# A change to a kernel

A Trainium2 kernel in raw Bass. Each change is traced through the code before it is run; then its result is given, and at the end why.

## The inputs

From the reference program:

~~~python
D_MODEL = 1024
BATCH = 1
SEQ = 256
DEPTH = 2
N_MEM = 256
EPS = 1e-6
NEG = -1e30
NSA_HEAD_DIM = 64
NSA_HEADS = (D_MODEL // 2) // NSA_HEAD_DIM
NSA_KV_GROUPS = 2
NSA_Q_WIDTH = NSA_HEADS * NSA_HEAD_DIM
NSA_KV_WIDTH = NSA_KV_GROUPS * NSA_HEAD_DIM
L_CMP = 32
D_CMP = 16
CMP_HIDDEN = 2 * NSA_HEAD_DIM
L_SLC = 64
N_SLC_SEL = 16
WINDOW = 512
Q_BLOCK = 128
FORCE_BONUS = 1.0e3
SGU_WIDTH = D_MODEL // 4
SGU_GROUPS = 4
SGU_CHUNK = 128
POOL_WIDTH = D_MODEL // 4
POOL_WINDOWS = (2, 4, 8, 16)
N_BRANCH = 3
IN_SPLITS = (NSA_Q_WIDTH, 6 * NSA_KV_WIDTH, 3 * NSA_HEADS, 2 * SGU_WIDTH, POOL_WIDTH, N_BRANCH * D_MODEL)
IN_WIDTH = NSA_Q_WIDTH + 6 * NSA_KV_WIDTH + 3 * NSA_HEADS + 2 * SGU_WIDTH + POOL_WIDTH + N_BRANCH * D_MODEL
XA_HEADS = 4
XA_HEAD_DIM = 128
XA_WIDTH = XA_HEADS * XA_HEAD_DIM
PEER_HEADS = 8
PEER_KEYS = 128
PEER_EXPERTS = PEER_KEYS * PEER_KEYS
PEER_QDIM = 128
PEER_TOPK = 16
PEER_BLOCK = 128
kernel_name = "hybrid_nsa_sgu_pool_peer_block"
~~~

The reference program's inputs, by name, type and shape:

~~~text
x: float32 [1, 256, 1024]
mem: float32 [1, 256, 1024]
mix_norm: float32 [2, 1024]
w_in: float32 [2, 1024, 5144]
nsa_q_norm: float32 [2, 64]
nsa_k_norm: float32 [2, 3, 64]
cmp_pe: float32 [2, 2, 32, 64]
cmp_w1: float32 [2, 2, 32, 64, 128]
cmp_w2: float32 [2, 2, 128, 64]
sgu_ln_g: float32 [2, 256]
sgu_ln_b: float32 [2, 256]
sgu_w: float32 [2, 4, 128, 128]
sgu_b: float32 [2, 4, 128]
pool_w: float32 [2, 4, 64, 64]
pool_scale: float32 [2, 256]
lift_a: float32 [2, 512, 1024]
lift_b: float32 [2, 256, 1024]
lift_c: float32 [2, 256, 1024]
w_out: float32 [2, 1024, 1024]
xa_norm: float32 [2, 1024]
mem_norm: float32 [2, 1024]
xa_wq: float32 [2, 1024, 512]
xa_wk: float32 [2, 1024, 512]
xa_wv: float32 [2, 1024, 512]
xa_q_norm: float32 [2, 128]
xa_k_norm: float32 [2, 128]
xa_wo: float32 [2, 512, 1024]
ffn_norm: float32 [2, 1024]
peer_wq: float32 [2, 1024, 1024]
peer_keys1: float32 [2, 128, 64]
peer_keys2: float32 [2, 128, 64]
peer_u: float32 [2, 16384, 1024]
peer_v: float32 [2, 16384, 1024]
~~~

## The kernel

This version passes the check below. Parts that the changes do not touch are left out, as marked.

~~~python
from contextlib import ExitStack
import numpy as np
import concourse.bass as bass
from concourse import mybir
F32 = mybir.dt.float32
F32R = mybir.dt.float32r
BF16 = mybir.dt.bfloat16
U32 = mybir.dt.uint32
ALU = mybir.AluOpType
ACT = mybir.ActivationFunctionType
AX = mybir.AxisListType
P = 128
DEPTH, D, S, MEM = 2, 1024, 256, 256
EPS, NEG = 1e-6, -1e30
HEADS, DK, KVG = 8, 64, 2
# ... lines 16 to 19 left out
SGU_W, SGU_G, POOL_W = 256, 4, 256
# ... lines 21 to 23 left out
T = S // P
KD = D // P
COL = 512
# ... lines 27 to 42 left out
ORDER = [(b, k) for b in BLOCKS for k in range(pieces_of(b))]
# ... lines 44 to 50 left out
ORDER[_at:_at + KD] = [(f"xo{n}", k) for n, k in ((0, 0), (1, 0), (0, 1), (1, 1), (0, 2), (0, 3), (1, 2), (1, 3))]
# ... lines 52 to 55 left out
LAST = {b: i + 1 for i, (b, _) in enumerate(ORDER)}
FIRST = {b: i for i, (b, _) in reversed(list(enumerate(ORDER)))}
XQ_DONE = (ORDER.index(("xq", 3)) + 1, LAST["xq"])
# ... lines 59 to 65 stand in the diff
GROUP = 4
UNITS = [(t, g, q) for g in range(KVG) for t in range(T) for q in range(GROUP)]
USES += [("s0", 0), ("s1", 1)]
for _u in range(len(UNITS)):
    USES += [(f"p_T{_u}", 2)]
    if _u + 2 < len(UNITS):
        USES += [(f"s{_u + 2}", _u % 2)]
# ... lines 73 to 83 stand in the diff
G_STEPS = S // G_TOK
HALF = KEYS // 2
# ... lines 86 to 97 left out
C_MIX, C_XA, C_FFN, C_MEM = 0, 8, 16, 24
C_QN, C_KN, C_XQN, C_XKN, C_PSC, C_SB, C_END = 32, 33, 36, 37, 38, 40, 44
# ... lines 100 to 126 left out
def trunk(nc, x, mem, stream, cols, parb, parr, lnrow, zgw, consts, pm, tril, out):
    ctx = ExitStack()
    with ctx:
# ... lines 130 to 136 left out
        X = sb("X", [P, T, D])
        h_rows = sb("h_rows", [P, KD, 2, S], F32R)
        h_hi, h_lo = h_rows[:, :, 0, :], h_rows[:, :, 1, :]
# ... lines 140 to 142 left out
        col = sb("col", [P, C_END])
# ... lines 144 to 159 left out
        memx, xn, junk = (region(n, T * D, T, D) for n in ("memx", "xn", "junk"))
        mk, mv, zq, sg, ot, tmp = (region(n, T * 512, T, 512) for n in ("mk", "mv", "zq", "sg", "o", "tmp"))
# ... lines 162 to 184 left out
        ob, vn = (region(n, T * SGU_W, T, SGU_W) for n in ("ob", "vn"))
        dT = region("dT", 512, 2, S)
        yT = region("yT", 512, 2, S)
# ... lines 188 to 195 left out
        merged = region("merged", T * D, T, D)
# ... lines 197 to 211 left out
        def rows_of(tag, kt):
            return (h2_hi, h2_lo) if tag in SECOND and kt < KD // 2 else (h_hi, h_lo)
# ... lines 214 to 256 left out
        acc = ctx.enter_context(nc.psum_tensor("acc", [P, 4, COL], F32))
# ... lines 258 to 273 left out
        PER = dict(
            layer_free=2, half_free=1,
# ... lines 276 to 282 stand in the diff
            sgw_ready=1, ln_mean=1, ln_sqrt=1, vn_ready=1, ob_ready=1,
# ... lines 284 to 296 left out
        turn, seen = {}, [0] * 4
# ... lines 298 to 310 left out
        def bank(name):
            return aux[:, turn[name][0], :]
        class Engine:
# ... lines 314 to 317 left out
            def wait(self, name, k=None):
                s = sig[name]
                self.e.wait_ge(s.sem, self.value(s, s.per if k is None else k))
# ... lines 321 to 323 left out
            def wait_drained(self, use):
                b, j = turn[use]
                self.e.wait_ge(drained[b].sem, self.value(drained[b], j + 1))
# ... lines 327 to 333 left out
            def wait_pieces(self, n):
                self.e.wait_ge(used, self.layer * PIECES + (SLOTS + n))
            def settle(self):
                self.e.sem_inc(settled, 1)
            def step(self, ins, name=None, drains=None, block=None):
                if drains is not None:
                    b, j = turn[drains]
                    ins.then_inc(drained[b].sem, 1)
                    drained[b].sent += 1
                    self.wait_drained(drains)
                elif block is not None:
                    s = sig[f"acc_free{PARITY[block]}"]
                    ins.then_inc(s.sem, 1)
                    s.sent += 1
                    self.wait_block(block)
                elif name is not None:
                    s = sig[name]
                    ins.then_inc(s.sem, 1)
                    s.sent += 1
                    self.e.wait_ge(s.sem, self.value(s, s.sent))
                else:
                    self.n += 1
                    ins.then_inc(self.own, 1)
                    self.e.wait_ge(self.own, self.n)
# ... lines 358 to 368 left out
        def _(sp):
# ... lines 370 to 384 left out
            for t in range(T):
                for i, dh in enumerate((1, 0)):
                    sp.wait_ge(rows_final, 2 * t + i + 1)
                    cs = slice(dh * COL, (dh + 1) * COL)
                    sp.dma_start(out[t * P:(t + 1) * P, cs], X[:, t, cs]).then_inc(out_done, 16)
            sp.wait_ge(out_done, 2 * T * 16)
        @block.gpsimd
        def _(pool):
            pool.sem_inc(lo_ready, HELD)
            for layer in range(DEPTH):
                for first, end in ((0, SHARED), (SHARED, PIECES)):
                    with pool.Fori(0, (end - first) // HELD) as i:
                        for k in range(HELD):
# ... lines 398 to 404 left out
                            nc.gpsimd.tensor_tensor(w_lo[:, k % SLOTS, :], raw[:, k // PER_CHUNK, k % PER_CHUNK, :],
                                                    w_hi[:, k % SLOTS, :].bitcast(F32), ALU.subtract).then_inc(lo_ready, 1)
        @block.scalar
        def _(act):
            def load_memory(a, at):
                act.dma_start(memx, mem.rearrange("(t p) d -> p t d", p=P)).then_inc(sig["mem_in"].sem, 16)
                act.dma_start(col[:], cols[at].rearrange("o p c -> p (o c)")).then_inc(sig["mem_in"].sem, 16)
            def memory_hi(a, i):
                a.wait_filled(f"mem_T{i}")
                src = bank(f"mem_T{i}").rearrange("p (k t) -> p k t", t=S)
                for k in range(2):
                    kt = 2 * i + k
                    a.step(nc.scalar.activation(h_hi[:, kt, :], src[:, k, :], ACT.Copy,
                                                scale=col[:, C_MEM + kt:C_MEM + kt + 1]), "mem_hi" if k else None)
# ... lines 419 to 422 left out
            act.dma_start(col[:], cols[0:1].rearrange("o p c -> p (o c)")).then_inc(mem_first, 16)
# ... lines 424 to 426 left out
            def hi_piece(k, turn_value, free_value):
                act.wait_ge(chunk_in[(k // PER_CHUNK) % RAW], turn_value)
                act.wait_ge(used, free_value)
                nc.scalar.activation(w_hi[:, k % SLOTS, :], raw[:, (k // PER_CHUNK) % RAW, k % PER_CHUNK, :],
                                     ACT.Copy).then_inc(hi_ready, 1)
            hi_piece(0, 16, 1)
            first.wait_filled("mem_T0")
            act.dma_start(X[:], x.rearrange("(t p) d -> p t d", p=P)).then_inc(x_in, 16)
# ... lines 435 to 444 left out
            for layer in range(DEPTH):
# ... lines 446 to 451 left out
                def hi(n, late=False):
                    for _ in range(n):
                        k = done[0]
                        hi_piece(k, layer * TURNS + (k // PER_TURN + 1) * 16, layer * PIECES + (k + 1))
                        done[0] += 1
                        for m in range(5):
                            if done[0] == LAST[f"z_m{m}"] + SLOTS:
                                due.append(m)
                                if not late:
                                    read_gates(due.pop())
                def read_gates(m):
                    b = f"z_m{m}"
                    a.wait_pieces(LAST[b])
# ... lines 465 to 477 stand in the diff
                                                    accum_out=xsq[:, 2 * n + t:2 * n + t + 1]),
# ... lines 479 to 492 left out
                for name, size, src in (("zgw", 256, zgw), ("w1", 4256, parb), ("sgw", 896, parr)):
                    act.dma_start(big[:, OFF[name]:OFF[name] + size],
                                  src[bass.ds(layer, 1)].rearrange("o p c -> p (o c)")).then_inc(params, 16)
# ... lines 496 to 499 left out
                act.dma_start(region("tril", 256), tril).then_inc(params, 16)
# ... lines 501 to 514 stand in the diff
                root(ssh, "qk_mean", "qk_sqrt")
                hi(5)
# ... lines 517 to 521 left out
                a.step(nc.scalar.activation(zg_parts, bank("zg_p")[:, 0:S], ACT.Copy), drains="zg_p")
# ... lines 523 to 529 left out
                a.step(nc.scalar.activation(hid_parts, bank("hid_p")[:, 0:CMP_HID], ACT.Copy), drains="hid_p")
                a.wait_filled("hid")
                a.step(nc.scalar.activation(hidT[:, :, :, 0:N_CMP], bank("hid")[:, 0:64].rearrange(
                    "p (c g n) -> p c g n", c=2, g=2)[:, :, :, 0:N_CMP], ACT.Gelu_apprx_tanh), drains="hid")
                a.wait_filled("zg")
                a.step(nc.scalar.activation(ng, bank("zg")[:, 0:48].rearrange("p (t c) -> p t c", t=T), ACT.Tanh,
                                            scale=0.5),
                       drains="zg")
# ... lines 538 to 542 left out
                for u, (t, g, q) in enumerate(UNITS):
                    w = P * (t + 1)
                    a.wait("s_ready", u + 1)
                    for br in range(2):
                        at = GROUP * br + q
                        a.step(nc.scalar.activation(sring[:, u % 2, br, 0:w], sring[:, u % 2, br, 0:w], ACT.Exp,
                                                    bias=nmx[:, u % 2, br:br + 1],
                                                    accum_out=sums[:, (u // GROUP) % 2, at:at + 1]),
                               "p_exp" if br == 1 else None)
                    if due:
                        read_gates(due.pop())
                    if u == 0:
                        a.wait("cs_ready")
# ... lines 556 to 579 stand in the diff
                    half_squares(n)
# ... lines 581 to 588 left out
                def x_exps(u):
                    a.wait("xs_ready", u + 1)
                    for t in range(T):
                        rows = bank(f"xs{u}")[:, t * MEM:(t + 1) * MEM]
# ... lines 593 to 595 left out
                def x_probs(u):
                    use = f"xp_T{u}"
                    a.wait_filled(use)
                    a.step(nc.scalar.activation(xpT[:, u], bank(use).rearrange("p (n s) -> p n s", n=4), ACT.Copy), drains=use)
# ... lines 600 to 607 left out
                x_exps(0)
                x_square(1)
# ... lines 610 to 628 stand in the diff
                    half_squares(n)
                    hi((3, 2)[n])
# ... lines 631 to 643 stand in the diff
                    at = slice(key, key + 1) if isinstance(i, int) else bass.ds(i * 4 + key, 1)
                    return experts[:, at, :].rearrange("p o t -> p (o t)")
                def key_out(i, key):
                    if in_halves(key):
                        per_body = 4 if key >= HALF else len(SUMMED)
                        act.wait_ge(sig["u_sum"].sem, layer * SUMS + i * per_body + sums_before(key + 1))
                        rows = key_rows(i, key)
                    else:
                        act.wait_ge(used, layer * PIECES + i * 8 + (PROJ + SLOTS + 2 * (key + 1)))
                        rows = acc[:, key % 4, 0:S]
                    nc.scalar.activation(key_rows(i, key), rows, ACT.Gelu_apprx_tanh).then_inc(sig["u_out"].sem, 1)
                def key_hi(i, key):
                    if key >= 2:
                        act.wait_ge(used, layer * PIECES + i * 8 + (SLOTS + PROJ + U_PIECES + 2 * (key - 1)))
                    nc.scalar.activation(eg[:, key % 2, 0, :], key_rows(i, key), ACT.Copy).then_inc(sig["eg_hi"].sem, 1)
# ... lines 659 to 734 left out
        def _(pe_):
# ... lines 736 to 741 left out
            def memory_T(e, i, start=False):
                if not start or i >= 2:
                    e.wait("mem_in")
                e.wait_bank_free(f"mem_T{i}")
# ... lines 746 to 756 left out
            for layer in range(DEPTH):
# ... lines 758 to 761 left out
                def fill(ins, use):
                    b, _ = turn[use]
                    ins.then_inc(filled[b].sem, 1)
                    filled[b].sent += 1
                def transposes(use, sources, waited=False):
                    if not waited:
                        e.wait_bank_free(use)
                    at = 0
                    for src in sources:
                        rows = src.shape[0]
# ... lines 772 to 791 stand in the diff
                        wk = slice(h * P, (h + 1) * P)
                        pe_.matmul(dst, w_hi[:, slot, wk], r_hi, start=first and h % 2 == 0, stop=False, skip_group_check=True)
                        pe_.matmul(dst, w_hi[:, slot, wk], r_lo, start=False, stop=False, skip_group_check=True)
                        ins = pe_.matmul(dst, w_lo[:, slot, wk], r_hi, start=False, stop=last, skip_group_check=True)
                    return ins
                def x_query_piece(at, slot, k0, first, last):
                    for i in range(2):
                        r_hi, r_lo = h_hi[:, k0 + i, :], h_lo[:, k0 + i, :]
                        for h in range(2):
                            dst = acc[:, at, h * S:(h + 1) * S]
# ... lines 802 to 806 left out
                def take(n):
                    for _ in range(n):
                        b, k = ORDER[done[0]]
                        first, last = done[0] == FIRST[b], done[0] == LAST[b] - 1
                        if first:
                            i = BLOCKS.index(b)
                            s = sig[f"acc_free{PARITY[b]}"]
                            pe_.wait_ge(s.sem, s.value(layer, i // 2))
                        pe_.wait_ge(lo_ready, layer * PIECES + (HELD + done[0] + 1))
                        slot = done[0] % SLOTS
# ... lines 817 to 822 stand in the diff
                        elif tag == "fu":
                            ins = query_piece(PARITY[b] * 2, slot, r_hi[:, kt, :], r_lo[:, kt, :], first, last)
                        for t in range(T if tag not in ("fu", "xa") else 0):
                            dst = acc[:, PARITY[b] * 2 + t, :]
                            ts = slice(t * P, (t + 1) * P)
                            pe_.matmul(dst, r_hi[:, kt, ts], w_hi[:, slot, :], start=first, stop=False)
                            pe_.matmul(dst, r_hi[:, kt, ts], w_lo[:, slot, :], start=False, stop=False)
                            ins = pe_.matmul(dst, r_lo[:, kt, ts], w_hi[:, slot, :], start=False, stop=last)
                        ins.then_inc(used, 1)
                        done[0] += 1
                for n in range(T):
                    if n == 0:
                        e.wait("half_free", 0)
                    else:
# ... lines 837 to 844 stand in the diff
                take(8)
# ... lines 846 to 848 left out
                take(8)
# ... lines 850 to 867 left out
                e.wait("q_twice")
# ... lines 869 to 949 left out
                for t in range(T):
                    for h in range(8):
# ... lines 952 to 955 left out
                        if t == T - 1 and h >= 6:
# ... lines 957 to 963 stand in the diff
                    if u + 2 < len(UNITS):
                        scores(u + 2)
                    take(1)
# ... lines 967 to 970 left out
                    for br in range(2):
# ... lines 972 to 980 left out
                    if u in (2, 3):
                        e.wait_drained("pc_T")
                        e.wait_drained("cmp_v")
                        e.wait_bank_free(f"oc{u - 2}")
# ... lines 985 to 999 stand in the diff
                    for t in range(T):
# ... lines 1001 to 1035 left out
                take(1)
                xvalues(1)
                take(3)
                xprobs(2)
                xprobs(3)
                xvalues(2)
                xvalues(3)
# ... lines 1043 to 1053 stand in the diff
                    dst = acc[:, q % 4, 0:S]
                    pe_.matmul(dst, wh, h_hi[:, kt, :], start=(kt == 0), stop=False)
                    pe_.matmul(dst, wh, h_lo[:, kt, :], start=False, stop=False)
                    return pe_.matmul(dst, w_lo[:, r % SLOTS, wk * P:(wk + 1) * P], h_hi[:, kt, :],
                                      start=False, stop=(kt == KD - 1))
                def key_both(r, kt):
                    q, wk = r // 2, kt % 4
# ... lines 1061 to 1068 left out
                def first_keys(k0, n=2):
                    for r in range(2 * k0, 2 * (k0 + n)):
# ... lines 1071 to 1073 left out
                        for k in range(4):
                            kt = (r % 2) * 4 + k
# ... lines 1076 to 1080 left out
                e.wait_block("pq1")
# ... lines 1082 to 1127 left out
                def value_piece(i, k0, r, start=False, stop=False):
# ... lines 1129 to 1133 left out
                    for t in range(T):
                        ts = slice(t * P, (t + 1) * P)
                        dst = acc[:, 2 * dh + t, :]
# ... lines 1137 to 1158 left out
                def last_pieces():
                    pe_.wait_ge(sig["eg_ready"].sem, layer * KEYS + KEYS)
                    pe_.wait_ge(lo_ready, layer * PIECES + (HELD + PROJ + U_PIECES + 2 * KEYS))
                    for t in range(T):
                        ts = slice(t * P, (t + 1) * P)
                        for dh, slot in ((1, 6 % SLOTS), (0, 7 % SLOTS)):
                            dst = acc[:, 2 * dh + t, :]
# ... lines 1166 to 1175 left out
        def _(dve):
# ... lines 1177 to 1184 left out
            def memory_lo(d, i):
                d.wait("mem_hi", i + 1)
                src = bank(f"mem_T{i}").rearrange("p (k t) -> p k t", t=S)
                for k in range(2):
                    kt = 2 * i + k
                    ins = V.scalar_tensor_tensor(out=h_lo[:, kt, :], in0=src[:, k, :], scalar=col[:, C_MEM + kt:C_MEM + kt + 1],
                                                 in1=h_hi[:, kt, :].bitcast(F32), op0=ALU.mult, op1=ALU.subtract)
                    if k:
                        d.step(ins, drains=f"mem_T{i}")
# ... lines 1194 to 1214 left out
            for layer in range(DEPTH):
                marks = counts()
                d = Engine(dve, layer, dve_step)
# ... lines 1218 to 1239 stand in the diff
                    for t in range(T):
                        d.step(V.tensor_scalar(dst[:, t, :], src[:, t, :], v[:, t:t + 1], None, ALU.mult),
                               name if t == T - 1 else None)
                def read_block(b, dsts, scale=None):
                    d.wait_pieces(LAST[b])
                    n = len(dsts)
                    for i, (t, c0, c1, dst) in enumerate(dsts):
                        src = acc[:, PARITY[b] * 2 + t, c0:c1]
# ... lines 1248 to 1255 left out
                rows_norm(ssx, X, xn, "xn_ready")
# ... lines 1257 to 1259 left out
                d.step(V.memset(hidT, 0.0))
# ... lines 1261 to 1275 stand in the diff
                d.step(V.tensor_tensor(mkh, mkh, ssh[:, 0:8].unsqueeze(2).broadcast_to((P, 8, XD)), ALU.mult), "mk_n")
# ... lines 1277 to 1281 left out
                for i in range(2):
                    d.wait_filled(f"mk_T{i}")
                    d.step(V.tensor_scalar(mkT[:, 2 * i:2 * i + 2, :], bank(f"mk_T{i}").rearrange("p (h m) -> p h m", h=2),
                                           col[:, C_XKN:C_XKN + 1], col[:, C_XQN:C_XQN + 1], ALU.mult, ALU.mult),
                           drains=f"mk_T{i}")
                for t in range(T):
                    src = zkv[:, t, 0:2, :].rearrange("p c (g d) -> p (c g) d", g=2).unsqueeze(2).broadcast_to((P, 4, 2, DK))
# ... lines 1289 to 1303 left out
                for c in range(2):
                    use = f"raw_T{c}"
                    d.wait_filled(use)
                    rows = bank(use).rearrange("p (g n l r) -> p g l n r", g=KVG, l=8, r=2)
                    for lh in range(2):
                        for r in range(2):
# ... lines 1310 to 1314 left out
                            if lh and r:
                                d.step(ins, drains=use)
# ... lines 1317 to 1322 left out
                for t in range(T):
                    for br in range(2):
                        r = ssh[:, 16 + 4 * br + 2 * t:18 + 4 * br + 2 * t].unsqueeze(2).unsqueeze(3).broadcast_to((P, 2, 2, DK))
                        src = zkv[:, t, 2 + 2 * br, :].rearrange("p (g c) -> p g c", g=2).unsqueeze(2).broadcast_to((P, 2, 2, DK))
# ... lines 1327 to 1336 left out
                for br in range(2):
# ... lines 1338 to 1340 left out
                    gain = col[:, C_KN + 1 + br:C_KN + 2 + br]
                    src = v[:, 0].rearrange("p (c j) -> p c j", c=2)
# ... lines 1343 to 1345 left out
                    d.step(V.tensor_scalar(k_late[:, br].rearrange("p c j -> p (c j)"), v[:, 1], gain, None, ALU.mult), drains=use)
                def query_rows(i):
                    use = f"q_T{i}"
                    d.wait_filled(use)
                    d.step(V.tensor_scalar(q_rows[:, 2 * i:2 * i + 2, :], bank(use).rearrange("p (h s) -> p h s", h=2),
                                           col[:, C_QN:C_QN + 1], None, ALU.mult), drains=use)
                def group_queries(n):
                    g, t = n // T, n % T
                    src = q_rows[:, GROUP * g:GROUP * (g + 1), t * P:(t + 1) * P]
                    dst, low = q_parts[:, t], slice(DK, P)
# ... lines 1356 to 1372 left out
                for t in range(T):
                    use = f"pool_d{t}"
                    d.wait_filled(use)
                    d.step(V.tensor_copy(dT[:, :, t * P:(t + 1) * P], bank(use)[:, 0:S].rearrange("p (m s) -> p m s", m=2)),
                           drains=use)
# ... lines 1378 to 1396 left out
                for t in range(T):
                    for g in range(SGU_G):
# ... lines 1399 to 1402 left out
                        if t == T - 1 and g == SGU_G - 1:
                            d.step(ins, drains="mixed")
# ... lines 1405 to 1409 left out
                for m in range(2):
                    ins = V.tensor_scalar(yT[:, m, :], bank("pool_y")[:, m * S:(m + 1) * S],
                                          col[:, C_PSC + m:C_PSC + m + 1], None, ALU.mult)
                    if m:
                        d.step(ins, drains="pool_y")
# ... lines 1415 to 1417 left out
                d.step(V.tensor_scalar(kc_rows[:, :, 0:N_CMP], bank("kc_T")[:, 0:32].rearrange("p (g n) -> p g n", g=2)[:, :, 0:N_CMP],
                                       col[:, C_KN:C_KN + 1], None, ALU.mult), drains="kc_T")
                def unit_scores(u):
# ... lines 1421 to 1424 left out
                    d.step(stt(sring[:, u % 2, :, 0:w], bank(use)[:, 0:2 * w].rearrange("p (h s) -> p h s", h=2), DK ** -0.5,
                               mask, ALU.mult, ALU.add), drains=use)
                    d.step(V.tensor_reduce(nmx[:, u % 2, :], sring[:, u % 2, :, 0:w], AX.X, ALU.max, negate=True), "s_ready")
                unit_scores(0)
                for n in range(2):
                    d.wait_filled(f"cmp_s{n}")
                    for t in range(T):
                        ins = stt(sc[:, t, n:8:2, :], bank(f"cmp_s{n}")[:, t * 64:(t + 1) * 64].rearrange("p (h n) -> p h n", h=4),
                                  DK ** -0.5, cneg[:, t, :].unsqueeze(1).broadcast_to((P, 4, 16)), ALU.mult, ALU.add)
                        if t:
                            d.step(ins, drains=f"cmp_s{n}")
# ... lines 1436 to 1441 left out
                def combine(use, shares, weights, dst):
# ... lines 1443 to 1446 left out
                    d.step(V.tensor_tensor(dst.rearrange("p (h c) -> p h c", h=8), bank(use).rearrange("p (h c) -> p h c", h=8),
                                           coef.unsqueeze(2).broadcast_to((P, 8, DK)), ALU.mult), drains=use)
                def combine_group(n, done):
# ... lines 1450 to 1452 left out
                    dst = ot[:, t, g * GROUP * DK:(g + 1) * GROUP * DK]
# ... lines 1454 to 1457 left out
                for u, (t, g, q) in enumerate(UNITS):
# ... lines 1459 to 1461 left out
                    d.step(V.tensor_copy(pT[:, u % 2, 0:n, :], bank(use)[:, 0:n * P].rearrange("p (n s) -> p n s", n=n)), drains=use)
# ... lines 1463 to 1468 left out
                    if u == 0:
                        d.wait("cs_exp")
                        d.step(V.tensor_tensor(sc, sc, cone.unsqueeze(2).broadcast_to((P, 2, 8, 16)), ALU.mult))
                        d.step(V.tensor_reduce(cmx, scf, AX.X, ALU.add))
                        d.step(V.tensor_scalar(cmx, cmx, 1e-30, None, ALU.max), "pc_ready")
                    if u == 1:
                        d.wait_filled("pc_T")
                        d.step(V.tensor_copy(pcT, bank("pc_T")[:, 0:256].rearrange("p (t s) -> p t s", t=2)), drains="pc_T")
# ... lines 1477 to 1484 stand in the diff
                d.wait_block("z_m5")
                def gate(branch, n):
# ... lines 1487 to 1489 left out
                    for t in range(T):
                        dst = merged[:, t, n * COL:(n + 1) * COL] if branch == 1 else tmp[:, t, :]
                        d.step(stt(dst, gates[:, t, gs], 1.0, acc[:, PARITY[b] * 2 + t, :], ALU.add, ALU.mult),
                               block=b if t else None)
                def merge(n, done=None):
                    cs = slice(n * COL, (n + 1) * COL)
# ... lines 1496 to 1515 stand in the diff
                        v = X[:, t, n * COL:(n + 1) * COL]
                        d.step(V.tensor_tensor(v, v, acc[:, PARITY[b] * 2 + t, :], ALU.add), block=b if t else None)
# ... lines 1518 to 1525 stand in the diff
                d.step(V.tensor_scalar(ssx, ssx, XD * EPS / D, XD * EPS * EPS, ALU.mult, ALU.add), "x_mean")
# ... lines 1527 to 1536 left out
                def x_scale(u):
# ... lines 1538 to 1540 left out
                    for t in range(T):
                        ins = V.tensor_scalar(xring[:, u, t, :], bank(use)[:, t * MEM:(t + 1) * MEM], coef[:, 2 * u + t:2 * u + t + 1],
                                              None, ALU.mult)
                        if t:
                            d.step(ins, drains=use)
                        else:
                            d.step(ins)
                def x_probs(u):
                    use = f"xp_T{u}"
                    d.wait_filled(use)
                    d.step(V.tensor_copy(xpT[:, u], bank(use).rearrange("p (n s) -> p n s", n=4)), drains=use)
# ... lines 1552 to 1569 left out
                xarg = xsums[:, 1, :]
                d.step(V.tensor_tensor(xarg.rearrange("p (h t) -> p h t", t=T), xarg.rearrange("p (h t) -> p h t", t=T),
# ... lines 1572 to 1583 stand in the diff
                    x_scale(u)
# ... lines 1585 to 1591 stand in the diff
                d.step(V.reciprocal(ssx, ssx))
                rows_norm(ssx, X, xn, "xn_ready")
# ... lines 1594 to 1599 left out
                def key_sum(i, key):
                    dve.wait_ge(used, layer * PIECES + i * 8 + (PROJ + SLOTS + 2 * (key + 1)))
                    at = slice(key, key + 1) if isinstance(i, int) else bass.ds(i * 4 + key, 1)
                    V.tensor_reduce(experts[:, at, :].rearrange("p o t -> p (o t)"),
                                    acc[:, key % 4, :].rearrange("p (n s) -> p s n", n=2),
                                    AX.X, ALU.add).then_inc(sig["u_sum"].sem, 1)
# ... lines 1606 to 1612 left out
                def keys_between(weight):
                    passed[0] += weight
                    while passed[0] >= SPACING:
                        passed[0] -= SPACING
                        while not in_halves(next_key[0]):
                            next_key[0] += 1
# ... lines 1619 to 1626 stand in the diff
                    for i in range(4):
                        use = f"ps{t}_{i}"
                        d.wait_filled(use)
                        d.step(V.tensor_scalar(rs[t][:, 4 * (i // 2):4 * (i // 2) + 4, i % 2, :],
                                               bank(use).rearrange("p (h k) -> p h k", h=4), ssx[:, t:t + 1], None, ALU.mult),
                               drains=use)
# ... lines 1633 to 1923 left out
~~~

## The check

Each version is built for the chip and then run in the instruction-level simulator with its race detector on. The run must end, and the outputs must be finite and agree with the reference within bounds. A version can fail by a data race, a semaphore race, a deadlock, NaN or inf, wrong values, a read of memory that it has not written, or a refusal by the build. The simulator fills memory that was never written with NaN and refuses most reads of bytes that still belong to an earlier tile.

## Change 1, to the kernel above

~~~diff
--- before.py
+++ after.py
@@ -59,7 +59,7 @@
 SHARED = PROJ + U_PIECES + V_PIECES // 2
 PARITY = {b: (i + 1) % 2 for i, b in enumerate(BLOCKS)}
 assert PROJ % HELD == 0
-USES = [(f"mem_T{i}", i) for i in range(4)] + [(f"mix_T{i}", i) for i in range(4)]
+USES = [(f"mem_T{i}", i) for i in range(4)] + [(f"mix_k{k}", k % 4) for k in range(8)]
 USES += [("mk_T0", 0), ("mk_T1", 1), ("zg_p", 2), ("raw_T0", 0), ("raw_T1", 1), ("kn_T0", 3), ("kn_T1", 0),
          ("q_T0", 1), ("hid_p", 2), ("pool_d0", 0), ("pool_d1", 3), ("hid", 2), ("zg", 1), ("q_T1", 0), ("cmp_k", 2), ("cmp_v", 3),
          ("q_T2", 1), ("q_T3", 0), ("mixed", 3), ("pool_y", 2), ("kc_T", 1), ("cmp_s0", 3), ("cmp_s1", 2)]
@@ -73,11 +73,11 @@
     if _u % GROUP == 0:
         USES += [(f"o{_u // GROUP}", 3)]
     USES += {1: [("pc_T", 2)], 2: [("oc0", 2)], 3: [("oc1", 2)]}.get(_u, [])
-USES += [("br_T2", 0), ("br_T0", 1), ("br_T1", 2)]
-USES += [(f"mg_T{i}", (i + 3) % 4) for i in range(4)] + [(f"xa_T{i}", (i + 3) % 4) for i in range(4)]
+USES += [("br_k4", 0), ("br_k5", 1), ("br_k0", 2), ("br_k1", 3), ("br_k2", 0), ("br_k3", 1)]
+USES += [(f"{r}_k{k}", (k + 2) % 4) for r in ("mg", "xa") for k in range(8)]
 USES += [("xs0", 0), ("xs1", 1), ("xs2", 2), ("xp_T0", 3), ("xs3", 0), ("xo_T0", 3), ("xp_T1", 1), ("xo_T1", 3), ("xp_T2", 2),
          ("xp_T3", 0), ("xo_T2", 1), ("xo_T3", 3)]
-USES += [(f"{r}_T{i}", (i + 2) % 4) for r in ("fu", "ff") for i in range(4)]
+USES += [(f"{r}_k{k}", (2, 0, 1, 3)[k % 4]) for r in ("fu", "ff") for k in range(8)]
 USES += [(f"ps0_{i}", i) for i in range(4)] + [(f"ps1_{i}", i) for i in range(4)]
 USES += [("slot_T0", 0), ("slot_T1", 1)]
 G_TOK = 8
@@ -276,7 +276,7 @@
             mem_in=32, params=16 * 6,
             mem_hi=4,
             x_sq=3, x_mean=3, x_sqrt=2, xn_ready=2,
-            hi_T=28, yrows_ready=1, q_twice=1,
+            hi_T=51, yrows_ready=1, q_twice=1,
             mk_mean=1, mk_sqrt=1, mk_n=1,
             rawd_ready=1, qk_mean=1, qk_sqrt=1, knd_ready=1, qn_ready=1, blk_ready=1,
             hidrep=1, kc_mean=1, kc_sqrt=1, kcd_ready=1,
@@ -465,13 +465,11 @@
                     for t in range(T):
                         a.step(nc.scalar.activation(gates[:, t, m * COL:(m + 1) * COL], acc[:, PARITY[b] * 2 + t, :],
                                                     ACT.Tanh, scale=0.5), block=b if t == T - 1 else None)
-                def hi_T(name, k0, nk, gain=1.0):
+                def hi_T(name, k, gain=1.0):
                     a.wait_filled(name)
-                    src = bank(name).rearrange("p (k t) -> p k t", t=S)
-                    for k in range(nk):
-                        scale = gain if isinstance(gain, float) else col[:, gain + k:gain + k + 1]
-                        a.step(nc.scalar.activation(rows_of(name[:2], k0)[0][:, k0 + k, :], src[:, k, :], ACT.Copy,
-                                                    scale=scale), "hi_T" if k == nk - 1 else None)
+                    scale = gain if isinstance(gain, float) else col[:, gain:gain + 1]
+                    a.step(nc.scalar.activation(rows_of(name[:2], k)[0][:, k, :], bank(name)[:, 0:S], ACT.Copy, scale=scale),
+                           "hi_T")
                 def half_squares(n):
                     for t in range(T):
                         a.step(nc.scalar.activation(junk[:, t, 0:COL], X[:, t, n * COL:(n + 1) * COL], ACT.Square,
@@ -501,14 +499,16 @@
                 hi(1)
                 act.dma_start(big[:, OFF["pm"]:OFF["pm"] + 1536], pm).then_inc(params, 16)
                 hi(1)
-                for i in range(2):
-                    hi_T(f"mix_T{i}", 2 * i, 2, C_MIX + 2 * i)
+                for k in range(4):
+                    hi_T(f"mix_k{k}", k, C_MIX + k)
                 hi(3)
-                a.wait_pieces(14)
-                hi_T("mix_T2", 4, 2, C_MIX + 4)
+                for k in (4, 5):
+                    a.wait_pieces(9 + k)
+                    hi_T(f"mix_k{k}", k, C_MIX + k)
                 hi(2)
-                a.wait_pieces(16)
-                hi_T("mix_T3", 6, 2, C_MIX + 6)
+                for k in (6, 7):
+                    a.wait_pieces(9 + k)
+                    hi_T(f"mix_k{k}", k, C_MIX + k)
                 hi(4)
                 root(ssh[:, 0:8], "mk_mean", "mk_sqrt")
                 hi(24)
@@ -556,24 +556,25 @@
                         a.step(nc.scalar.activation(sc, sc, ACT.Exp), "cs_exp")
                     if u == len(UNITS) - 1:
                         a.wait_pieces(LAST["z_m5"] - 2)
-                        hi_T("br_T2", 4, 2)
+                        for k in (4, 5):
+                            hi_T(f"br_k{k}", k)
                     hi(2, u < len(UNITS) - 1)
                 for k in range(2):
                     a.step(nc.scalar.activation(h_hi[:, 6 + k, :], yT[:, k, :], ACT.Copy), "hi_T" if k else None)
                 read_gates(5)
                 hi(4)
-                for i in range(2):
-                    hi_T(f"br_T{i}", 2 * i, 2, 0.5)
+                for k in range(4):
+                    hi_T(f"br_k{k}", k, 0.5)
                 hi(4)
                 a.step(nc.scalar.activation(st[:, 96:97], ident[:, 0:1], ACT.Sqrt))
                 hi(5)
                 for n in range(2):
-                    for i in (2 * n, 2 * n + 1):
-                        hi_T(f"mg_T{i}", 2 * i, 2, 0.5)
+                    for k in range(4 * n, 4 * n + 4):
+                        hi_T(f"mg_k{k}", k, 0.5)
                     hi((7, 10)[n])
                 for n in range(2):
-                    for i in (2 * n, 2 * n + 1):
-                        hi_T(f"xa_T{i}", 2 * i, 2, C_XA + 2 * i)
+                    for k in range(4 * n, 4 * n + 4):
+                        hi_T(f"xa_k{k}", k, C_XA + k)
                     if n == 1:
                         hi(2)
                     a.wait_block(f"out{n}")
@@ -610,19 +611,19 @@
                 x_exps(1)
                 x_probs(0)
                 hi(1)
-                hi_T("xo_T0", 0, 1)
+                hi_T("xo_T0", 0)
                 x_probs(1)
-                hi_T("xo_T1", 1, 1)
+                hi_T("xo_T1", 1)
                 x_exps(2)
                 x_exps(3)
                 hi(3)
-                hi_T("xo_T2", 2, 1)
+                hi_T("xo_T2", 2)
                 hi(1)
-                hi_T("xo_T3", 3, 1)
+                hi_T("xo_T3", 3)
                 hi(2)
                 for n in range(2):
-                    for i in (2 * n, 2 * n + 1):
-                        hi_T(f"fu_T{i}", 2 * i, 2, C_FFN + 2 * i)
+                    for k in range(4 * n, 4 * n + 4):
+                        hi_T(f"fu_k{k}", k, C_FFN + k)
                     if n == 1:
                         hi(2)
                     a.wait_block(f"xo{n}")
@@ -631,13 +632,12 @@
                 a.wait("x_mean", 3)
                 a.step(nc.scalar.activation(ssx, ssx, ACT.Sqrt), "x_sqrt")
                 hi(3)
-                for i in range(2):
-                    hi_T(f"ff_T{i}", 2 * i, 2, C_FFN + 2 * i)
-                    hi(1)
-                for i in range(2, 4):
-                    a.wait_pieces(FIRST["pq1"] + 2 * (i - 1))
-                    hi_T(f"ff_T{i}", 2 * i, 2, C_FFN + 2 * i)
-                    hi(1)
+                for k in range(8):
+                    if k >= 4:
+                        a.wait_pieces(FIRST["pq1"] + (k - 4) + 1)
+                    hi_T(f"ff_k{k}", k, C_FFN + k)
+                    if k % 2:
+                        hi(1)
                 hi(4)
                 assert done[0] == PROJ + SLOTS
                 def key_rows(i, key):
@@ -772,20 +772,21 @@
                         ins = pe_.transpose(bank(use)[:, at:at + rows], src, ident[0:rows, 0:rows])
                         at += rows
                     fill(ins, use)
-                def rows_T(uses, src, k0=0):
-                    for i, use in enumerate(uses):
-                        transposes(use, [src[:, t, k * P:(k + 1) * P] for k in (k0 + 2 * i, k0 + 2 * i + 1)
-                                         for t in range(T)])
+                def rows_T(tag, src, ks, k0=0):
+                    for k in ks:
+                        transposes(f"{tag}_k{k}", [src[:, t, (k - k0) * P:(k - k0 + 1) * P] for t in range(T)])
                 def rows_there(tag, kt):
-                    rows = (tag, kt if tag == "xo" else kt // 2)
+                    rows = ("y", 0) if tag == "br" and kt >= 6 else (tag, kt // 2 if tag == "mem" else kt)
                     if rows not in waited:
                         waited.add(rows)
-                        if (tag, kt) == ("br", 6):
+                        if rows == ("y", 0):
                             e.wait("yrows_ready")
+                        elif tag == "mem":
+                            e.wait_drained(f"mem_T{kt // 2}")
                         elif tag == "xo":
                             e.wait_drained(f"xo_T{kt}")
                         else:
-                            e.wait_drained(f"{tag}_T{kt // 2}")
+                            e.wait_drained(f"{tag}_k{kt}")
                 def query_piece(at, slot, r_hi, r_lo, first, last):
                     for h in range(4):
                         dst = acc[:, at + h // 2, (h % 2) * S:(h % 2 + 1) * S]
@@ -817,6 +818,8 @@
                         tag, row = ROWS.get(b.rstrip("01"), ("mix", 0))
                         kt = row + k if tag != "xa" else 2 * (k % 4)
                         rows_there(tag, kt)
+                        if tag == "xa":
+                            rows_there(tag, kt + 1)
                         r_hi, r_lo = rows_of(tag, kt)
                         if tag == "xa":
                             ins = x_query_piece(PARITY[b] * 2 + k // 4, slot, 2 * (k % 4), k % 4 == 0, k % 4 == 3)
@@ -837,8 +840,10 @@
                         e.wait("layer_free", 0)
                     take((8, 3)[n])
                 e.wait("xn_ready", 1)
-                rows_T([f"mix_T{i}" for i in range(4)], xn)
-                take(21)
+                rows_T("mix", xn, range(4))
+                take(4)
+                rows_T("mix", xn, range(4, 8))
+                take(17)
                 e.wait("mk_n")
                 for i in range(2):
                     transposes(f"mk_T{i}", [mk[:, t, h * XD:(h + 1) * XD] for h in (2 * i, 2 * i + 1) for t in range(T)])
@@ -957,7 +962,7 @@
                             fill(ins, f"cmp_s{h % 2}")
                 for u, (t, g, q) in enumerate(UNITS):
                     if u == len(UNITS) - 1:
-                        rows_T(["br_T2"], ob)
+                        rows_T("br", ob, (4, 5), 4)
                     take(1)
                     e.wait("p_exp", u + 1)
                     transposes(f"p_T{u}", [sring[:, u % 2, br, c * P:(c + 1) * P] for br in range(2) for c in range(t + 1)])
@@ -985,15 +990,15 @@
                         fill(pe_.matmul(bank(f"oc{u - 2}"), pcT[:, u - 2, :], vblk, start=True, stop=True), f"oc{u - 2}")
                 take(4)
                 e.wait("o_ready")
-                rows_T(["br_T0", "br_T1"], ot)
+                rows_T("br", ot, range(4))
                 take(9)
                 for n in range(2):
                     e.wait("merged_ready", n + 1)
-                    rows_T([f"mg_T{i}" for i in (2 * n, 2 * n + 1)], merged, 4 * n)
+                    rows_T("mg", merged, range(4 * n, 4 * n + 4))
                     take((7, 10)[n])
                 for n in range(2):
                     e.wait_block(f"out{n}")
-                    rows_T([f"xa_T{i}" for i in (2 * n, 2 * n + 1)], X, 4 * n)
+                    rows_T("xa", X, range(4 * n, 4 * n + 4))
                     take((4, 5)[n])
                 def xscores(u):
                     e.wait_bank_free(f"xs{u}")
@@ -1043,11 +1048,13 @@
                 take(3)
                 for n in range(2):
                     e.wait_block(f"xo{n}")
-                    rows_T([f"fu_T{i}" for i in (2 * n, 2 * n + 1)], X, 4 * n)
+                    rows_T("fu", X, range(4 * n, 4 * n + 4))
                     take((3, 7)[n])
                 e.wait("xn_ready", 2)
-                rows_T([f"ff_T{i}" for i in range(4)], xn)
-                take(7)
+                rows_T("ff", xn, range(4))
+                take(2)
+                rows_T("ff", xn, range(4, 8))
+                take(5)
                 def key_in(r, kt):
                     q, wk = r // 2, kt % 4
                     wh = w_hi[:, r % SLOTS, wk * P:(wk + 1) * P]
@@ -1218,22 +1225,18 @@
                 hiT = [0]
                 def stt(o, i0, s, i1, op0, op1):
                     return V.scalar_tensor_tensor(out=o, in0=i0, scalar=s, in1=i1, op0=op0, op1=op1)
-                def lo_T(name, k0, nk, gain=1.0, src=None):
+                def lo_T(name, k, gain=1.0, src=None):
                     hiT[0] += 1
                     d.wait("hi_T", hiT[0])
-                    r_hi, r_lo = rows_of(name[:2], k0)
-                    if src is None:
-                        src = bank(name).rearrange("p (k t) -> p k t", t=S)
-                    for k in range(nk):
-                        dst, hi = r_lo[:, k0 + k, :], r_hi[:, k0 + k, :].bitcast(F32)
-                        g = gain if isinstance(gain, float) else col[:, gain + k:gain + k + 1]
-                        ins = stt(dst, src[:, k, :], g, hi, ALU.mult, ALU.subtract)
-                        if k < nk - 1:
-                            d.step(ins)
-                        elif name in turn:
-                            d.step(ins, drains=name)
-                        else:
-                            d.step(ins, name)
+                    r_hi, r_lo = rows_of(name[:2], k)
+                    g = gain if isinstance(gain, float) else col[:, gain:gain + 1]
+                    d.step(stt(r_lo[:, k, :], bank(name)[:, 0:S], g, r_hi[:, k, :].bitcast(F32), ALU.mult, ALU.subtract), drains=name)
+                def lo_y():
+                    hiT[0] += 1
+                    d.wait("hi_T", hiT[0])
+                    for k in range(2):
+                        d.step(stt(h_lo[:, 6 + k, :], yT[:, k, :], 1.0, h_hi[:, 6 + k, :].bitcast(F32), ALU.mult, ALU.subtract),
+                               "yrows_ready" if k else None)
                 def mean(v, n, name):
                     d.step(V.tensor_scalar(v, v, 1.0 / n, EPS, ALU.mult, ALU.add), name)
                 def rows_norm(v, src, dst, name):
@@ -1261,15 +1264,15 @@
                 d.step(V.memset(kc_rows, 0.0))
                 d.step(V.memset(blk, 0.0))
                 read_block("mem_k", [(t, 0, COL, mk[:, t, :]) for t in range(T)], ssm)
-                for i in range(2):
-                    lo_T(f"mix_T{i}", 2 * i, 2, C_MIX + 2 * i)
+                for k in range(4):
+                    lo_T(f"mix_k{k}", k, C_MIX + k)
                 mkh = mk.rearrange("p t (h c) -> p (t h) c", c=XD)
                 tmph = tmp.rearrange("p t (h c) -> p (t h) c", c=XD)
                 d.step(V.tensor_tensor(tmph, mkh, mkh, ALU.mult))
                 d.step(V.tensor_reduce(ssh[:, 0:8], tmph, AX.X, ALU.add))
                 mean(ssh[:, 0:8], XD, "mk_mean")
-                for i in (2, 3):
-                    lo_T(f"mix_T{i}", 2 * i, 2, C_MIX + 2 * i)
+                for k in range(4, 8):
+                    lo_T(f"mix_k{k}", k, C_MIX + k)
                 read_block("mem_v", [(t, 0, COL, mv[:, t, :]) for t in range(T)], ssm)
                 d.wait("mk_sqrt")
                 d.step(V.reciprocal(ssh[:, 0:8], ssh[:, 0:8]))
@@ -1477,8 +1480,9 @@
                     if u in (2, 3):
                         combine(f"oc{u - 2}", ng[:, u - 2, 0:24:3], cmx[:, (u - 2) * 8:(u - 1) * 8], ot[:, u - 2, :])
                     if u == len(UNITS) - 1:
-                        lo_T("br_T2", 4, 2)
-                        lo_T("yrows_ready", 6, 2, src=yT)
+                        for k in (4, 5):
+                            lo_T(f"br_k{k}", k)
+                        lo_y()
                     if q == GROUP - 1:
                         combine_group(u // GROUP, "o_ready" if u == len(UNITS) - 1 else None)
                 d.wait_block("z_m4")
@@ -1496,20 +1500,20 @@
                     d.step(V.tensor_tensor(merged[:, :, cs], merged[:, :, cs], tmp, ALU.add), done)
                 gate(1, 0)
                 gate(2, 0)
-                for i in range(2):
-                    lo_T(f"br_T{i}", 2 * i, 2, 0.5)
+                for k in range(4):
+                    lo_T(f"br_k{k}", k, 0.5)
                 merge(0)
                 gate(1, 1)
                 gate(0, 0)
                 merge(0, "merged_ready")
                 gate(2, 1)
                 merge(1)
-                for i in range(2):
-                    lo_T(f"mg_T{i}", 2 * i, 2, 0.5)
+                for k in range(4):
+                    lo_T(f"mg_k{k}", k, 0.5)
                 gate(0, 1)
                 merge(1, "merged_ready")
-                for i in range(2, 4):
-                    lo_T(f"mg_T{i}", 2 * i, 2, 0.5)
+                for k in range(4, 8):
+                    lo_T(f"mg_k{k}", k, 0.5)
                 def add_block(b, n):
                     d.wait_pieces(LAST[b])
                     for t in range(T):
@@ -1518,8 +1522,8 @@
                 def add_rows(block, tag, gain, k):
                     for n in range(2):
                         add_block(f"{block}{n}", n)
-                        for i in (2 * n, 2 * n + 1):
-                            lo_T(f"{tag}_T{i}", 2 * i, 2, gain + 2 * i)
+                        for row in range(4 * n, 4 * n + 4):
+                            lo_T(f"{tag}_k{row}", row, gain + row)
                     d.wait("x_sq", k)
                     d.step(V.tensor_tensor(ssx, xsq[:, 0:2], xsq[:, 2:4], ALU.add))
                 add_rows("out", "xa", C_XA, 2)
@@ -1572,12 +1576,12 @@
                                        ssx.unsqueeze(1).broadcast_to((P, 2, T)), ALU.add))
                 root_guess(xr[:, 4:8], xarg)
                 d.step(V.tensor_copy(xval, xarg))
-                lo_T("xo_T0", 0, 1)
+                lo_T("xo_T0", 0)
                 root_step(xr[:, 4:8], xval, xtmp, ROOT_SCALE)
                 root_step(xr[:, 4:8], xval, xtmp, 1.0)
                 root_step(xr[:, 4:8], xval, xtmp, 1.0)
                 x_bias(2)
-                lo_T("xo_T1", 1, 1)
+                lo_T("xo_T1", 1)
                 x_top(3)
                 x_bias(3)
                 for u in (2, 3):
@@ -1585,7 +1589,7 @@
                 for u in (2, 3):
                     x_probs(u)
                 for u in (2, 3):
-                    lo_T(f"xo_T{u}", u, 1)
+                    lo_T(f"xo_T{u}", u)
                 add_rows("xo", "fu", C_FFN, 3)
                 mean(ssx, D, "x_mean")
                 d.wait("x_sqrt", 2)
@@ -1619,8 +1623,8 @@
                         if next_key[0] <= EXP_AT:
                             sum_keys(next_key[0] + 1)
                 read_queries(0)
-                for i in range(4):
-                    lo_T(f"ff_T{i}", 2 * i, 2, C_FFN + 2 * i)
+                for k in range(8):
+                    lo_T(f"ff_k{k}", k, C_FFN + k)
                 read_queries(1)
                 d.step(V.tensor_copy(ranks, iota16.unsqueeze(1).unsqueeze(3).broadcast_to((P, 2, TOPK, PH))))
                 def read_scores(t):
~~~

### Trace

1. The diff, in order.
 - USES: the 256-column uses `mix_k`, `br_k`, `mg_k`, `xa_k`, `fu_k`, `ff_k` replace two-row 512-column uses of the four aux banks.
 - PER: `hi_T` goes from 28 to 51.
 - ScalarE: `hi_T` handles one row. The loops over mix, br, mg, xa, fu and ff widen, and the `wait_pieces` values change for mix and ff.
 - TensorE: `rows_T` and `rows_there` work per row. xa also calls `rows_there(tag, kt + 1)`. mix and ff are split by `take(4)` and `take(2)`.
 - VectorE: `lo_T` is per row, and the y rows move to `lo_y`.

2. Does the semaphore count 51 match? ScalarE sends mix 8, br_k4 and br_k5 2, y 1, br_k0..3 4, mg 8, xa 8, xo 4, fu 8 and ff 8. That sums to 51. The old sum is 4+1+1+2+4+4+4+4+4 = 28, so the bookkeeping rule is the same. VectorE's `hiT[0]` runs in the same order: mix 1..8, br_k4 9, br_k5 10, `lo_y` 11, br_k0 12, on to ff_k7 at 51. No `lo_T` can pass on the increment of another row.

3. Are operands and slices right? `rows_T("br", ob, (4, 5), 4)` reads columns (k-4)*128, which are 0 and 128 of the 256-wide `ob`. For `merged`, `X`, `xn` and `ot`, k0 is 0 and k is absolute, so k=7 reads 896..1023 and k=3 on `ot` reads 384..511. Each use gets two 128-column transposes, 256 fp32, half a 2 KiB bank, and both readers take `bank(name)[:, 0:S]`. Each gain is absolute (`C_MIX + k`), where the old `gain + k` was relative to `C_MIX + 2 * i`. The rows agree.

4. Bank order for mix: k0..k3 take banks 0..3 behind mem_T0..3, and k4..k7 take 0..3 again. TensorE issues k0..3, `take(4)`, then k4, which needs mix_k0 drained. VectorE drains it after `read_block("mem_k")` and `hi_T` 1. Eleven pieces were taken by then, so mem_k's eight are done. ScalarE's `hi_T` 1 needs only the k0 fill. No cycle appears there.

5. Can `take(4)` itself hang? It takes pieces 11..14, all mem rows, so no mix row is needed. Piece 14 needs ScalarE to have converted 15 pieces before ScalarE sits at the mix_k4 fill. The `hi` calls before `hi(1)` are left out, so the exact number N at that point is not printed. The old code bounds it: `wait_pieces(14)` at that place means N is at least 14, one short of a proof. Running ahead is limited by `used` (piece k waits for k+1, with a SLOTS credit), and the projection part of the layer ends with `assert done[0] == PROJ + SLOTS`, so ScalarE normally stands several slots ahead. Only N exactly 14 would hang; nothing printed shows that value.

6. Are the mix row overwrites safe? The waits become `9 + k`: 13, 14, 15, 16. Mem row k of the second block is piece 8+k, finished when 9+k pieces are done. Row 4 needs 13 and row 7 needs 16, so each wait covers its own row. The fills come at 15 pieces, and rows 6 and 7 can then use pieces 15 and 16 of `take(17)`. Before that take, TensorE needs only banks 0..3 drained from k0..3, so it reaches piece 15. Rows 0..3 have no wait in either version; the definition of `SECOND` that decides their buffer is left out, and the row sets are unchanged.

7. br at unit 15: `br_k4` uses bank 0 after s14, `br_k5` bank 1 after s15. Is s15 drained before TensorE stops there? ScalarE's exp for unit 15 waits `s_ready` 16, produced after s15's drain. VectorE must reach that without p_T15, since p_T15 needs `p_exp` 16. So s15's drain cannot depend on anything after `rows_T`. Then br_k0 (bank 2) follows p_T15, br_k1 (bank 3) follows o3, and br_k2 and br_k3 (banks 0 and 1) follow br_k4 and br_k5. All are drained by unit 15's VectorE code, which ends in `o_ready`; TensorE waits for that anyway.

8. `lo_y`: is `yrows_ready` raised once, after both rows? The step is named only for k=1, after k=0's step waited. `rows_there` maps br rows 6 and 7 to ("y", 0), which waits for it once. br rows 4 and 5 each wait for their own drain, so row 5 is not left behind row 4's wait.

9. mg and xa: banks run 2,3,0,1 twice. mg_k0..3 follow br_k0, k1, k2, k3 on those banks. mg_k4 needs mg_k0 drained; VectorE runs `lo_T` for mg 0..3 before `merge(1, "merged_ready")`, which TensorE awaits first. xa_k4 needs xa_k0, drained before VectorE's `add_block("out1")`, whose block TensorE also awaits. An xq piece reads rows 2*(k%4) and the next one; the added second call covers the odd row. xs0, xs1, xs2 and xp_T0 then queue behind xa_k6, k7, k4 and k5.

10. fu and ff: banks run 2,0,1,3, matching i.e. xp_T2, xp_T3, xo_T2, xo_T3 as previous users. fu_k4 follows fu_k0, drained before `add_block("xo1")`. For ff, count from the end: TensorE has 7 pieces left of PROJ at ff_k0, so `take(2)` leaves 5. ScalarE has hi(1)+hi(1)+hi(4) = 6 left at ff_k4, so it has converted PROJ + SLOTS - 6. Its newest piece waits for PROJ - 6 uses, and `take(2)` reaches PROJ - 5. TensorE's own need, PROJ - 5 pieces converted, holds with SLOTS at least 1. No cycle.

11. ff overwrites: the old waits freed rows 4 and 5 at FIRST+2 and 6 and 7 at FIRST+4; the new ones are FIRST+1..+4 for rows 4..7. FIRST+1 for row 4 requires pq1's first piece to read row 4. Its ORDER line is left out. However, ff_k4's fill sits behind `take(2)` in TensorE order, and the Trainium skill's tensor-engine page states that matmuls start and complete in program order. With 7 pieces left and pq1's eight last, three pq1 pieces precede the fill, so rows 4 and 5 are finished even if those two are swapped; the fill waits for these. Row 6 then needs FIRST+3, row 7 FIRST+4.

12. PSUM access: the Trainium skill's PSUM page makes two engines on one bank and quadrant an error. Here filled orders TensorE before ScalarE, `hi_T` orders ScalarE before VectorE, and drained orders VectorE before the next fill. Each bank carries one row at a time.

13. Forecast. No printed line fails. The riskiest new access is the fill of mix_k4 behind `take(4)`: its bank is closed by mix_k0's drain, and only an unprinted, unlikely N of 14 would stall it. The next risk is the tighter ff_k4 wait, backed by `take(2)`. A pass is expected.

Verdict before the run: it passes the check (chance of passing: 83 in 100).

### Result

The version passed the check. It also gave the right result on a Trainium2 chip.

## Why change 1 passed

A near version deadlocked:

~~~text
DeadlockException: Deadlock detected!
simulate(): machine quiescent with 24 timeline(s) still parked — deadlock:
  Core 0: DVE waits for ACT, ACT waits for DVE.
  The program has branches, so an instruction said to be still to come may never run.
  Core 0: DVE is stuck at I-11544 (TensorTensor, kernel.py:1528): x_sq (Sem113) is 2 and must be >= 7. ACT I-1168 (Activation, kernel.py:475) would add 1, but comes 75 instructions after I-1043, where ACT is stuck; 3 more instructions would add to it.
[cut]
~~~

From that version to this one:

~~~diff
--- before.py
+++ after.py
@@ -1523,6 +1523,6 @@
                     for n in range(2):
                         add_block(f"{block}{n}", n)
-                        for k in range(4 * n, 4 * n + 4):
-                            lo_T(f"{tag}_k{k}", k, gain + k)
+                        for row in range(4 * n, 4 * n + 4):
+                            lo_T(f"{tag}_k{row}", row, gain + row)
                     d.wait("x_sq", k)
                     d.step(V.tensor_tensor(ssx, xsq[:, 0:2], xsq[:, 2:4], ALU.add))
~~~

The easiest line to break was in `add_rows(block, tag, gain, k)`. Its last parameter `k` is the target of `d.wait("x_sq", k)`, 2 for the "out" call and 3 for the "xo" call. This change turns the inner loop into one that counts rows, and names the counter `row`: `for row in range(4 * n, 4 * n + 4)`. The parameter therefore survives to the wait.

The near version wrote `for k in range(4 * n, 4 * n + 4)`. After n = 1, `k` is 7, so VectorE waits for 7. The message says exactly this: x_sq "is 2 and must be >= 7", and 2 is the value the intended call asks for. VectorE stops there. ScalarE, whose later Activation would add to x_sq, is itself parked waiting for VectorE. With `x_sq=3` and DEPTH 2, the layers send six, so a target of 7 in layer 0 would not be met anyway.

The deciding rule is Python's: a loop variable rebinds the function's parameter of the same name. The 7 in the message confirms it.

The other counts agree as well: `hi_T=51` equals the sends on ScalarE and the `lo_T` and `lo_y` calls on VectorE. The simulator passed this version, and the chip run gave the right result.

The trace in hindsight. The forecast was right, by steps 2 and 4 to 12, which cover counts, bank order and row overwrites. None of them looked at the x_sq wait after the loop in `add_rows`; step 9 names `add_block("out1")` and passes over it, so the closest risk was left unexamined.

Step 6 is false in "rows 6 and 7 can then use pieces 15 and 16 of take(17)". Row 6 needs 15 pieces done, already reached by 8 + 3 + 4, and row 7 needs only one more, the sixteenth.

Steps 5, 6, 10 and 11 rest partly on left-out lines (the earlier `hi` calls, `SECOND`, ORDER). The pass settles the doubt in step 5: `take(4)` does not stall ScalarE at mix_k4.

To carry over. When a change renames or widens a loop inside a helper, check whether the new loop variable has the name of a parameter that a later wait in that helper still reads.
